# A change to a kernel

A Trainium2 kernel in Tile. Each change is traced through the code before it is run; then its result is given, and at the end why.

## The inputs

From the reference program:

~~~python
D_MODEL = 1024
BATCH = 1
SEQ = 1024
DEPTH = 1
CHUNK = 64
Q_BLOCK = 128
SB_WIDTH = D_MODEL // 2
SB_HEAD_DIM = 64
SB_HEADS = SB_WIDTH // SB_HEAD_DIM
ML_WIDTH = D_MODEL - SB_WIDTH
ML_HEADS = 4
ML_HEAD_DIM = ML_WIDTH // ML_HEADS
MIX_WIDTH = SB_WIDTH + ML_WIDTH
CONV_WIDTH = 4
IN_SIZES = (SB_WIDTH, SB_WIDTH, SB_WIDTH, 2 * ML_WIDTH, ML_WIDTH, ML_WIDTH, ML_HEADS, ML_HEADS)
IN_WIDTH = 3 * SB_WIDTH + 4 * ML_WIDTH + 2 * ML_HEADS
PEER_HEADS = 8
PEER_NKEYS = 128
PEER_EXPERTS = PEER_NKEYS * PEER_NKEYS
PEER_TOPK = 16
PEER_QDIM = 256
PEER_HALF = PEER_QDIM // 2
PEER_TOKEN_BLOCK = 128
N_MOD = 6
EPS = 1e-6
kernel_name = "hybrid_stickbreak_mlstm_peer_adaln"
_drawn_inputs = setup_inputs
def setup_inputs(seed: int = 0) -> dict:
    key = jax.random.key(seed)
    ks = jax.random.split(key, 20)
    nrm = jax.random.normal
    D = D_MODEL
    return {
        "x": nrm(ks[0], (BATCH, SEQ, D), jnp.float32),
        "c": nrm(ks[1], (BATCH, D), jnp.float32),
        "w_ada": nrm(ks[2], (DEPTH, D, N_MOD * D), jnp.float32) * (0.5 * D ** -0.5),
        "b_ada": nrm(ks[3], (DEPTH, N_MOD * D), jnp.float32) * 0.02,
        "g_norm1": 1.0 + 0.02 * nrm(ks[4], (DEPTH, D), jnp.float32),
        "w_in": nrm(ks[5], (DEPTH, D, IN_WIDTH), jnp.float32) * D ** -0.5,
        "b_igate": 0.1 * nrm(ks[6], (DEPTH, ML_HEADS), jnp.float32),
        "b_fgate": 3.0 + 3.0 * jax.random.uniform(ks[7], (DEPTH, ML_HEADS), jnp.float32),
        "conv_w": nrm(ks[8], (DEPTH, CONV_WIDTH, 2 * ML_WIDTH), jnp.float32) * CONV_WIDTH ** -0.5,
        "g_q_sb": 1.0 + 0.02 * nrm(ks[9], (DEPTH, SB_HEAD_DIM), jnp.float32),
        "g_k_sb": 1.0 + 0.02 * nrm(ks[10], (DEPTH, SB_HEAD_DIM), jnp.float32),
        "g_out_sb": 1.0 + 0.02 * nrm(ks[11], (DEPTH, SB_HEADS, SB_HEAD_DIM), jnp.float32),
        "g_out_ml": 1.0 + 0.02 * nrm(ks[12], (DEPTH, ML_HEADS, ML_HEAD_DIM), jnp.float32),
        "w_out": nrm(ks[13], (DEPTH, MIX_WIDTH, D), jnp.float32) * MIX_WIDTH ** -0.5,
        "g_norm2": 1.0 + 0.02 * nrm(ks[14], (DEPTH, D), jnp.float32),
        "w_q_peer": nrm(ks[15], (DEPTH, D, PEER_HEADS * PEER_QDIM), jnp.float32) * D ** -0.5,
        "sub_keys": nrm(ks[16], (DEPTH, PEER_HEADS, 2, PEER_NKEYS, PEER_HALF), jnp.float32) * PEER_HALF ** -0.5,
        "expert_u": nrm(ks[17], (DEPTH, PEER_EXPERTS, D), jnp.float32) * D ** -0.5,
        "expert_v": nrm(ks[18], (DEPTH, PEER_EXPERTS, D), jnp.float32),
    }
def setup_inputs(seed=0):
    import zlib
    import numpy as np
    out = dict(_drawn_inputs(seed))
    spreads = {}
    factors = {'g_norm1': 4.454,
     'b_igate': 200.0,
     'g_q_sb': 7.626,
     'g_k_sb': 7.393,
     'g_out_sb': 50.415,
     'g_out_ml': 81.545,
     'g_norm2': 15.128}
    for name, (base, spread) in spreads.items():
        noise = np.random.default_rng([zlib.crc32(name.encode()), seed]).standard_normal(out[name].shape)
        drawn = base * np.exp(spread * noise) if base else spread * noise
        out[name] = __import__('jax').numpy.asarray(drawn.astype(out[name].dtype))
    for name, factor in factors.items():
        out[name] = (out[name] * factor).astype(out[name].dtype)
    return out
~~~

## The kernel

This version passes the check below. Parts that the changes do not touch are left out, as marked.

~~~python
from contextlib import ExitStack
from itertools import islice
import concourse.bass as bass
import concourse.tile as tile
from concourse import mybir
from concourse.masks import make_identity
F32 = mybir.dt.float32
F32R = mybir.dt.float32r
BF16 = mybir.dt.bfloat16
I32 = mybir.dt.int32
U32 = mybir.dt.uint32
AF = mybir.ActivationFunctionType
ALU = mybir.AluOpType
AX = mybir.AxisListType
P = 128
S = 1024
D = 1024
KB = D // P
H = 512
NT = S // P
ND = 640
G = S - ND
# ... lines 23 to 40 stand in the diff
CNT = [16, 8, 5, 4, 3, 2, 2, 2] + [1] * 8
START = [sum(CNT[:r]) for r in range(17)]
NCAND = START[16]
def woven(*parts):
    live = [[g, 0, n] for g, n in parts]
    while live:
        x = min(live, key=lambda x: x[1] / x[2])
        step = next(x[0], live)
        if step is live:
            live.remove(x)
        else:
            x[1] += step or 1
            yield step
def weave(*parts):
    run(woven(*parts))
def chain(*gs):
    for g in gs:
        yield from g
def weighed(g, weight):
    for _ in g:
        yield weight
def urgent(tc, g, by):
    end = object()
    while True:
        with tc.high_priority(by):
            step = next(g, end)
        if step is end:
            return
        yield step
def run(g):
    for _ in g:
        pass
class Kernel:
    def __init__(self, ctx, tc, a, outs, dbg=None):
        self.ctx, self.tc, self.nc, self.a, self.outs, self.dbg = ctx, tc, tc.nc, a, outs, dbg
    def split(self, src, hi, lo, hi_eng="s", lo_eng="v"):
        nc = self.nc
        if hi_eng == "s":
            nc.scalar.copy(hi, src)
        else:
            nc.vector.tensor_copy(hi, src)
        e = nc.vector if lo_eng == "v" else nc.gpsimd
        e.tensor_sub(lo, src, hi.bitcast(F32))
    def mm3(self, out, sh, sl, mh, ml, start, stop, skip=False):
        mm = self.nc.tensor.matmul
        mm(out, sh, mh, start=start, stop=False, skip_group_check=skip)
        mm(out, sh, ml, start=False, stop=False, skip_group_check=skip)
        mm(out, sl, mh, start=False, stop=stop, skip_group_check=skip)
    def mm(self, out, st, mv, start, stop, skip=False):
# ... lines 90 to 93 left out
    def dump(self, name, ap, sl=None):
        if self.dbg and name in self.dbg:
            dst = self.dbg[name]
            self.nc.sync.dma_start(dst if sl is None else dst[sl], ap)
# ... lines 98 to 130 left out
        for n, shape in (("g1c", [P, KB]), ("g2c", [P, KB]), ("b_ada_c", [P, 48]), ("gq", [P, 1]), ("gk", [P, 1]),
                         ("gsb", [P, 4]), ("gml", [P, 4]), ("convT", [P, KB, 4]), ("bif", [P, 1])):
# ... lines 133 to 173 left out
    def sigmoid(self, out, x, t, mul=False):
# ... lines 175 to 177 left out
        nc.scalar.activation(t, t, AF.Ln, bias=1.0)
        nc.vector.scalar_tensor_tensor(out=t, in0=x, scalar=0.0, in1=t, op0=ALU.min, op1=ALU.subtract)
        if mul:
            nc.scalar.activation(t, t, AF.Exp)
# ... lines 182 to 193 stand in the diff
        nc.vector.tensor_mul(y, y, t)
        return y
    def weights(self, src, name, pool=None):
        w = pool or self.wp
        wh = w.tile([P, KB, 128], F32R, tag="wh", name=f"wh{name}", bufs=2)
        wl = w.tile([P, KB, 128], F32R, tag="wl", name=f"wl{name}", bufs=2)
        for q in range(4):
            ks = slice(2 * q, 2 * q + 2)
            wf = w.tile([P, 2, 128], F32, tag="wf", name=f"wf{name}_{q}", bufs=3)
            self.nc.sync.dma_start(wf, src[:, ks])
            self.split(wf, wh[:, ks], wl[:, ks], "s", "g")
        return wh, wl
    def start(self, hp, st):
        nc, a, pp = self.nc, self.a, self.pp
        xs = st.tile([P, KB, S], F32, tag="xs", name="xs")
        self.hh = hp.tile([P, KB, S], F32R, tag="hh", name="hh")
        self.hl = hp.tile([P, KB, S], F32R, tag="hl", name="hl")
        for f in range(2):
            fs = slice(f * H, f * H + H)
            ms = pp.tile([P, H], F32, tag="z", name=f"msx{f}")
            for k in range(KB):
                nc.sync.dma_start(xs[:, k, fs], a["xT"][:, k, fs])
                sq = st.tile([P, H], F32, tag="sq", name=f"sqx{f}_{k}", bufs=3)
# ... lines 217 to 243 left out
    def feat(self, nb, name, pool=None, tag="mm"):
        wh, wl = self.weights(self.a["w_in"][nb], name, pool)
        for f in range(2):
            fs = slice(f * H, f * H + H)
            ps = self.pp.tile([P, H], F32, tag=tag, name=f"ip{name}_{f}")
# ... lines 249 to 253 left out
        return [w.tile([P, H], F32R, tag=tag + x, name=f"{tag}{x}{name}", bufs=2) for x in "hl"]
# ... lines 255 to 262 left out
    def proj_sb(self, p):
        nc, w, pp = self.nc, self.wk, self.pp
        kv = []
        for isk in (1, 0):
            qk = self.parts("qk"[isk], f"s{p}")
            for f, ps in self.feat(isk * 4 + p, f"{'qk'[isk]}{p}", tag="mm" if p else "Cy"[isk]):
                nm = f"{'qk'[isk]}{p}_{f}"
                sq = w.tile([P, H], F32, tag="sq", name=f"sq{nm}", bufs=1)
                nc.scalar.activation(sq, ps, AF.Square)
                q = w.tile([P, H], F32, tag="kst", name=f"n{nm}", bufs=4)
                nc.scalar.copy(q, ps)
                ms = pp.tile([P, H], F32, tag="mm" if p else "z", name=f"ms{nm}")
# ... lines 275 to 284 left out
    def proj_v(self, nb, name, v, dst):
        nc, w = self.nc, self.wk
        for f, ps in self.feat(nb, name):
            t = w.tile([P, H], F32, tag="kst", name=f"{name}_{f}", bufs=4)
            nc.scalar.copy(t, ps)
            tp = self.pp.tile([P, H], F32, tag="mm", name=f"t{name}_{f}")
# ... lines 291 to 293 left out
            t = w.tile([P, H], F32, tag="kst", name=f"d{name}_{f}", bufs=4)
# ... lines 295 to 299 left out
    def proj_ml(self, h):
        nc, w = self.nc, self.wk
        kv = []
        for isk in (1, 0):
            b = 4 * isk + h
            tail = None
            hi, lo = self.parts("qk"[isk], f"m{h}")
            kv += [hi, lo]
            for f, ps in self.feat(12 + b, f"c{b}"):
                fs = slice(f * H, f * H + H)
                cr = w.tile([P, H + 3], F32, tag="cr", name=f"craw{b}_{f}", bufs=2)
                if f:
                    nc.vector.tensor_copy(cr[:, 0:3], tail)
                else:
                    nc.vector.memset(cr[:, 0:3], 0.0)
                nc.scalar.copy(cr[:, 3:], ps)
                tail = cr[:, H : H + 3]
                ca = w.tile([P, H], F32, tag="kst", name=f"cacc{b}_{f}", bufs=4)
                nc.scalar.activation(ca, cr[:, 0:H], AF.Copy, scale=self.convT[:, b, 0:1])
                for i in range(1, 4):
                    nc.vector.scalar_tensor_tensor(out=ca, in0=cr[:, i : i + H], scalar=self.convT[:, b, i : i + 1],
                                                   in1=ca, op0=ALU.mult, op1=ALU.add)
                t = w.tile([P, H], F32, tag="kst", name=f"csig{b}_{f}", bufs=4)
                self.sigmoid(ca, ca, t, 128.0 ** -0.5 if isk else 1.0)
                self.keep(ca, f, (hi, lo), self.kvm_d[h] if isk else None, self.qm_d[h])
                yield
        v = self.parts("v", f"m{h}")
        yield from self.proj_v(20 + h, f"vm{h}", v, self.kvm_d[h])
        self.kv["m", h] = kv + [x.rearrange("p (i n) -> p i n", n=P) for x in v]
    def proj_o(self, h):
        nc, w = self.nc, self.wk
        for f, ps in self.feat(24 + h, f"o{h}"):
            o = w.tile([P, H], F32, tag="kst", name=f"o{h}_{f}", bufs=4)
            t = w.tile([P, H], F32, tag="kst", name=f"osig{h}_{f}", bufs=4)
# ... lines 334 to 338 left out
        for f, ps in self.feat(28, "g", pool):
            self.nc.scalar.activation(self.graw[:, f * H : f * H + H], ps[0:36], AF.Identity, bias=self.bif[0:36, 0:1])
    def gates(self):
        nc, w, pp, c = self.nc, self.wk, self.pp, self.cp
        sel = w.tile([4, 4, P], F32, tag="sq", name="sel", bufs=1)
# ... lines 344 to 383 left out
        for T in range(1, NT):
# ... lines 385 to 391 left out
    def stick_step(self, c, j, k, q, v):
        nc, w, pp = self.nc, self.ak, self.pp
        mm = nc.tensor.matmul
        t0, width, q0, C, Y, name = c
        nb = (t0 + width) // P
        nm = f"{name}_{j}"
        off = max(0, j * P - t0)
        n = width - off
        diag, first, last = j * P >= t0, j == nb - 1, j == 0
        z = [pp.tile([P, H], F32, tag="z", name=f"z{nm}_{e}")[:, :n] for e in range(2)]
        ts = slice(q0 + off, q0 + width)
# ... lines 403 to 420 left out
        Cl = C[:, :, off:]
        mm(Cl, self.tri_r, Lh, start=first, stop=False, skip_group_check=True)
        mm(Cl, self.tri_r, Ll, start=False, stop=True, skip_group_check=True)
        W = new("W", 2 if len(v) == 2 else 3)
        nc.vector.tensor_sub(W, zs, Cl)
        if not last:
            mm(Cl, self.cot_r, Lh, start=False, stop=False, skip_group_check=True)
            mm(Cl, self.cot_r, Ll, start=False, stop=True, skip_group_check=True)
        nc.scalar.activation(W, W, AF.Exp)
        parts = [W]
        if len(v) == 2:
# ... lines 432 to 471 stand in the diff
        return (q,)
    def stream(self, src, nm):
        got = {}
        def get(j):
            if j not in got:
                got[j] = self.ak.tile([P, 2, P], F32, tag=f"kvr{nm[0]}", name=f"kvr{nm}_{j}", bufs=4)
                self.nc.sync.dma_start(got[j], src[:, j])
            return [(got[j][:, x],) for x in range(2)]
        return get
# ... lines 481 to 488 stand in the diff
        if f:
            q = self.load_q(self.qm_d[h][:, t0 - H : t0 - H + n], nmh, n)
            kv = self.stream(self.kvm_d[h], nmh)
            both = pp.tile([P, 2, 256], F32, tag="mm", name=f"nd{nmh}")
            N, dn = both[:, 0, :n], both[:, 1, :n]
        else:
            kh, kl, qh, ql, vh, vl = self.kv["m", h]
            q = qh, ql
            kv = lambda j: [(kh[:, j * P : (j + 1) * P], kl[:, j * P : (j + 1) * P]), (vh[:, j], vl[:, j])]
            N, dn = [pp.tile([P, H], F32, tag="y", name=f"{x}{nmh}")[:, :n] for x in ("num", "den")]
# ... lines 499 to 501 left out
        for j in range(nb):
# ... lines 503 to 506 left out
            first, last = j == 0, j == nb - 1
# ... lines 508 to 522 left out
            if f:
                v = [new(f"v{x}", f"v{x}{nm}", 2, F32R)[:, 0:P] for x in "hl"]
                self.split(k_v[1][0], *v, "s", "g")
            self.mm3(N[:, live], *v, ph[:, live], pl[:, live], first, last, f)
            nc.tensor.matmul(dn[:, live], self.ones_r, ph[:, live], start=first and not f, stop=False, skip_group_check=f)
            nc.tensor.matmul(dn[:, live], self.ones_r, pl[:, live], start=False, stop=last, skip_group_check=f)
            yield
        enm = new("Wh", f"enm{nmh}")[:, :n]
        nc.sync.dma_start(enm, self.enm_d[h, fs].partition_broadcast(P))
        d = new("W", f"d{nmh}")[:, :n]
        nc.scalar.activation(d, dn, AF.Abs)
        nc.vector.tensor_max(d, d, enm)
        nc.scalar.activation(d, d, AF.Ln)
# ... lines 536 to 575 stand in the diff
                nc.scalar.activation(acc, x1, AF.Square)
# ... lines 577 to 593 stand in the diff
            sh = self.mod[:, 24 + k : 25 + k]
            self.shifted(u, sh, h2[0][:, k], h2[1][:, k])
# ... lines 596 to 609 stand in the diff
    def to_tokens(self, i, src, dst, w):
        nc = self.nc
        nm = f"{dst.name}_{i}"
        tp = self.pp.tile([P, H], F32, tag="mm", name=f"tp{nm}")
        for q in range(4):
            nc.tensor.transpose(tp[:, q * P : (q + 1) * P], src[:, q * P : (q + 1) * P], self.ident)
        tk = w.tile([P, H], F32, tag="rq", name=f"tk{nm}", bufs=2)
        nc.scalar.copy(tk, tp)
# ... lines 618 to 641 stand in the diff
                yield 11
    def best(self, src, top, ix, tag, nm, w):
        v = self.nc.vector
        n = src[0].shape[-1]
        tiles = range(len(src))
        rest = [w.tile([P, n], F32, tag=tag, name=f"{tag}{nm}_{i}", bufs=4) for i in tiles]
        for i in tiles:
            v.max(out=top[i][:, 0:8], in_=src[i])
        for i in tiles:
            v.max_index(ix[i][:, 0:8], top[i][:, 0:8], src[i])
        for i in tiles:
            v.match_replace(out=rest[i], in_to_replace=top[i][:, 0:8], in_values=src[i], imm_value=NEG)
        for i in tiles:
            v.max(out=top[i][:, 8:16], in_=rest[i])
        for i in tiles:
# ... lines 657 to 663 stand in the diff
        ixf = new("ixf", 2, 16)
        v.tensor_copy(ixf, tix)
        i1, i2 = ixf[:, :, 0], ixf[:, :, 1]
        cand = new("cand", NCAND)
        for q in range(5):
            n = CNT[q]
            v.tensor_tensor(out=cand[:, :, START[q] : START[q] + n], in0=s1[:, :, q : q + 1].to_broadcast([P, nt, n]),
                            in1=s2[:, :, 0:n], op=ALU.add)
        v.tensor_tensor(out=cand[:, :, START[5] : START[8]].rearrange("p h (a b) -> p h a b", b=2),
                        in0=s1[:, :, 5:8].unsqueeze(3).to_broadcast([P, nt, 3, 2]),
# ... lines 674 to 678 left out
        tiles = range(nt)
        self.best([cand[:, i] for i in tiles], [bs[:, i] for i in tiles], [bp[:, i] for i in tiles], "mr2", nm, w)
        pos = new("pos", 16, dt=BF16)
# ... lines 682 to 698 left out
        v.tensor_sub(pos, pos, stf)
        e2 = dX
        self.lookup(pos, 1, ALU.is_equal, i2, e2, nm, w)
# ... lines 702 to 711 stand in the diff
        v.tensor_reduce(out=sm, in_=g, axis=AX.X, op=ALU.add)
        v.reciprocal(sm, sm)
        v.tensor_tensor(out=g, in0=g, in1=sm.to_broadcast([P, nt, 16]), op=ALU.mult)
    def lookup(self, pos, row, op, val, out, nm, w):
        nc, v = self.nc, self.nc.vector
        bc = [P, pos.shape[1], 16, 16]
# ... lines 718 to 724 stand in the diff
        nc, a, g = self.nc, self.a, self.gp
        half = T == NH
        n = HALF if half else P
        ns = NSEL * n // P
        h2 = g.tile([P, D], F32, tag="gh2", name=f"gh2_{T}", bufs=1)
        nc.sync.dma_start(h2[0:n], self.h2_d[0:n, T])
        idx = self.idx[:, T].rearrange("p h k -> p (h k)")
        gate = self.gate[:, T].rearrange("p h k -> p (h k)")
        if half:
            nc.sync.dma_start(h2[n:P], self.h2_d[0:n, T])
            ix = g.tile([P, NSEL], I32, tag="gix", name="gix", bufs=1)
            gt = g.tile([P, NSEL], F32, tag="ggt", name="ggt", bufs=1)
            for dst, src in ((ix, idx), (gt, gate)):
                nc.vector.tensor_copy(dst[0:n, 0:ns], src[0:n, 0:ns])
                nc.sync.dma_start(dst[n:P, 0:ns], src[0:n, ns:NSEL])
# ... lines 740 to 746 stand in the diff
                                           accum_out=A[:, k : k + 1])
            yield G_STEP
        self.gelu(A, A)
        nc.vector.tensor_mul(A, A, gate)
# ... lines 751 to 768 stand in the diff
        nc.sync.dma_start(self.outs[0][T * P : T * P + n, :], y[0:n])
    def gelu(self, out, x):
        self.nc.scalar.activation(out, x, AF.Gelu)
    def gathers(self):
        for T in ([NH] if HALF else []) + list(range(NH)):
# ... lines 774 to 788 stand in the diff
        for hf in range(0 if T else (P - ND0) // TB, P // TB):
            st = wb.tile([P, P, TB], F32, tag="wst", name=f"wst{T}_{hf}", bufs=2)
            for q in range(TB // 4):
                ts = slice(TB * hf + 4 * q, TB * hf + 4 * q + 4)
                nm = f"{T}_{hf}_{q}"
                o1 = wb.tile([P, P, 4], BF16, tag="wo1", name=f"wo1_{nm}", bufs=4)
                nc.vector.tensor_tensor(out=o1, in0=self.iota_b, in1=i1[:, ts].unsqueeze(1).to_broadcast([P, P, 4]),
                                        op=ALU.is_equal)
                o2 = wb.tile([P, 4, P], F32, tag="wo2", name=f"wo2_{nm}", bufs=4)
                if q % 8 in ACT_HOT:
                    for t in range(4):
                        nc.scalar.activation(o2[:, t], self.iota, AF.Abs, bias=i2n[:, ts.start + t : ts.start + t + 1])
                    nc.scalar.activation(o2, o2, AF.Relu, scale=-1.0, bias=1.0)
                else:
                    nc.vector.tensor_tensor(out=o2, in0=self.iota.unsqueeze(1).to_broadcast([P, 4, P]),
                                            in1=i2g[:, 0, ts].unsqueeze(2).to_broadcast([P, 4, P]), op=ALU.is_equal)
# ... lines 805 to 811 stand in the diff
                yield 1.8
# ... lines 813 to 819 stand in the diff
        for b in range(NB):
            uf = dn.tile([P, KB, P], F32, tag="uf", name=f"uf{b}", bufs=2)
            nc.sync.dma_start(uf, a["UT"][b])
            uh = dn.tile([P, KB, P], F32R, tag="uh", name=f"uh{b}", bufs=2)
            ul = dn.tile([P, KB, P], F32R, tag="ul", name=f"ul{b}", bufs=2)
            self.split(uf, uh, ul, "s", "g")
            vf = dn.tile([P, D], F32, tag="vf", name=f"vf{b}", bufs=1)
            nc.sync.dma_start(vf, a["V"][b * P : (b + 1) * P, :])
            vh = dn.tile([P, D], F32R, tag="vh", name=f"vh{b}", bufs=GB + 1)
            vl = dn.tile([P, D], F32R, tag="vl", name=f"vl{b}", bufs=GB + 1)
            self.split(vf, vh, vl, "s", "g")
            if b % BB == 0:
                wt = dn.tile([P, ND // TB, BB, TB], F32, tag="dw", name=f"dw{b}", bufs=2)
                nc.sync.dma_start(wt, self.w_d[:, :, b : b + BB].rearrange("g i b t -> i g b t"))
# ... lines 834 to 842 stand in the diff
            gh = dn.tile([P, ND], F32R, tag="dgh", name=f"dgh{b}", bufs=GB + 1)
            gl = dn.tile([P, ND], F32R, tag="dgl", name=f"dgl{b}", bufs=GB + 1)
            self.split(g, gh, gl)
            held.append((vh, vl, gh, gl))
            yield 6
            while len(held) > GB or (held and b == NB - 1):
                self.dense_out(yr, y, held[:GB], b <= GB, b == NB - 1 and len(held) <= GB)
                yield 6 * len(held[:GB])
                held = held[GB:]
        for i in range(KB):
            x1 = dn.tile([P, ND], F32, tag="dg", name=f"dx1_{i}", bufs=3)
            nc.sync.dma_start(x1, self.x1_d[i][:, G:])
            for ys, cs in ((yr[i // 2][:, i % 2], slice(0, NR)), (y[:, i], slice(NR, ND))):
                nc.vector.scalar_tensor_tensor(out=x1[:, cs], in0=ys, scalar=self.mod[:, 40 + i : 41 + i], in1=x1[:, cs],
                                               op0=ALU.mult, op1=ALU.add)
            nc.sync.dma_start(self.outs[1][i * P : (i + 1) * P, :], x1)
    def dense_out(self, yr, y, held, first, last):
        nc = self.nc
        for i in range(KB):
# ... lines 862 to 865 left out
            ps = self.pp.tile([P, H], F32, tag="mm", name=f"dy{i}")[:, : ND - NR]
            for q, (vh, vl, gh, gl) in enumerate(held):
                self.mm3(ps, vh[:, ds], vl[:, ds], gh[:, NR:], gl[:, NR:], q == 0, q == len(held) - 1)
            if first:
                nc.vector.tensor_copy(y[:, i], ps)
            else:
                nc.vector.tensor_add(y[:, i], y[:, i], ps)
    def build(self):
        tc, nc, ctx, a = self.tc, self.nc, self.ctx, self.a
        self.consts()
# ... lines 876 to 882 stand in the diff
        self.x1t_d, self.h2_d = dr.tile([P, 4, D], F32, name="x1t_d"), dr.tile([P, 4, D], F32, name="h2_d")
        self.h2e_d = tiles("h2e_d", KB, [P, ND0])
        self.dm_d, self.enm_d = dr.tile([4, S], F32, name="dm_d"), dr.tile([4, S], F32, name="enm_d")
        self.g2_d = dr.tile([D], F32, name="g2_d")
        self.w_d = dr.tile([ND // TB, P, NB, TB], F32, name="w_d")
        self.pp = pool("ps", 2, space=bass.MemoryType.PSUM)
        self.kv = {}
        with ExitStack() as st:
            open_ = lambda n: st.enter_context(tc.tile_pool(name=n, bufs=1, reuse_waits="tile"))
# ... lines 892 to 898 left out
            self.wp, hp = open_("wp"), open_("hp")
            with tc.tile_pool(name="st", bufs=1, reuse_waits="tile") as self.wk:
                self.start(hp, self.wk)
                self.gates_in(self.wk)
            self.wk = self.ak = open_("wk")
            run(self.proj_sb(0))
# ... lines 905 to 911 stand in the diff
                    weave((chain(*map(self.proj_o, range(4))), 8), (self.mlstm(h, 0), 5), (rest, 1))
        run_in = lambda name, side="left": tc.tile_pool(name=name, bufs=1, side=side, reuse_waits="tile")
        sel = ctx.enter_context(run_in("selp"))
        self.i1 = sel.tile([P, 5, 8, 16], F32, tag="i1", name="i1")
        self.i2 = sel.tile([P, 5, 8, 16], F32, tag="i2", name="i2")
# ... lines 917 to 945 stand in the diff
    return np.concatenate([got[0], got[1].T]).reshape(1, S, D)
def layouts(inputs):
    import numpy as np
# ... lines 949 to 952 left out
    def blocks(w):
        k, n = w.shape
# ... lines 955 to 996 left out
~~~

## The check

Each version is built for the chip and then run in the instruction-level simulator with its race detector on. The run must end, and the outputs must be finite and agree with the reference within bounds. A version can fail by a data race, a semaphore race, a deadlock, NaN or inf, wrong values, a read of memory that it has not written, or a refusal by the build. The simulator fills memory that was never written with NaN and refuses most reads of bytes that still belong to an earlier tile. Tile gives a tile its slot at its first write; tiles of one tag take their slots in the order in which the code first writes them, while other ready work may be reordered; a deadlock over slots is found when the kernel is built.

## Change 1, to the kernel above

~~~diff
--- before.py
+++ after.py
@@ -23,18 +23,21 @@
 NH = G // P
 HALF = G % P
 ND0 = ND - H
-GRP = [(0, ND // 2), (ND // 2, ND // 2)]
+GROUPS = [(0, 512), (512, 256), (768, 256)]
+GRP = [(0, ND - 256), (ND - 256, 256)]
 NR = 256
-UNITS = [(0, 4), (4, 2), (6, 2)]
 TB = 32
 BB = 4
 Y_STEP = 2.5
 Y_BY = 500
 G_STEP = 1.0
-G_FIRST = 60
+X_W = 300
+G_C = (40, 40, 20)
 ACT_HOT = (1, 3, 5, 7)
 NB = 128
 GB = 2
+GU = 4
+SC_TAG = ("mm", "mm", "y")
 EPS = 1e-6
 NEG = -1e30
 NSEL = 128
@@ -182,12 +185,12 @@
             nc.vector.scalar_tensor_tensor(out=out, in0=t, scalar=float(mul), in1=x, op0=ALU.mult, op1=ALU.mult)
         else:
             nc.scalar.activation(out, t, AF.Exp)
-    def rsqrt_wide(self, ms, tag, n=H, pool=None):
+    def rsqrt_wide(self, ms, tag, n=H, pool=None, width=H):
         nc, w = self.nc, pool or self.wk
-        y = w.tile([P, H], F32, tag="rw_y", name=f"rwy{tag}", bufs=2)[:, :n]
+        y = w.tile([P, width], F32, tag="rw_y", name=f"rwy{tag}", bufs=2)[:, :n]
         nc.scalar.activation(y, ms, AF.Ln, bias=self.eps[:, 0:1])
         nc.scalar.activation(y, y, AF.Exp, scale=-0.5)
-        t = w.tile([P, H], F32, tag="rw_t", name=f"rwt{tag}", bufs=1)[:, :n]
+        t = w.tile([P, width], F32, tag="rw_t", name=f"rwt{tag}", bufs=1)[:, :n]
         nc.scalar.activation(t, y, AF.Square)
         nc.vector.scalar_tensor_tensor(out=t, in0=ms, scalar=self.eps[:, 0:1], in1=t, op0=ALU.add, op1=ALU.mult)
         nc.vector.tensor_scalar(out=t, in0=t, scalar1=-0.5, scalar2=1.5, op0=ALU.mult, op1=ALU.add)
@@ -432,40 +435,55 @@
             parts = [new("Wh", 2, F32R), new("Wl", 2, F32R)]
             self.split(W, *parts, "v", "g")
         self.mm(Y[:, :, off:], v, parts, first, last, True)
-    def stick(self, p, u):
-        nc, w, pp = self.nc, self.ak, self.pp
-        s0 = u * H
-        y = w.tile([P, H], F32, tag="yo", name=f"ysb{p}_{u}", bufs=1)
-        if u:
-            q = self.load_q(self.qs_d[p], f"s{p}", H)
-            kv = self.stream(self.kvs_d[p], f"s{p}")
-        else:
-            kh, kl, qh, ql, vh, vl = self.kv["s", p]
-            q = qh, ql
-            kv = lambda j: [(kh[:, j * P : (j + 1) * P], kl[:, j * P : (j + 1) * P]), (vh[:, j], vl[:, j])]
+    def stick(self, p):
+        kh, kl, qh, ql, vh, vl = self.kv["s", p]
+        y = self.ak.tile([P, H], F32, tag="yo", name=f"ysb{p}_0", bufs=1)
         runs = []
-        for t0 in (s0 + 256, s0):
-            C, Y = [pp.tile([P, 2, 256], F32, tag=t, name=f"{t}{p}_{t0}") for t in "Cy"]
-            runs.append((t0, 256, t0 - s0, C, Y, f"{p}_{t0}"))
-        for j in range(4 * u + 3, -1, -1):
-            k, v = kv(j)
+        for t0 in (256, 0):
+            C, Y = [self.pp.tile([P, 2, 256], F32, tag=t, name=f"{t}{p}_{t0}") for t in "Cy"]
+            runs.append((t0, 256, t0, C, Y, f"{p}_{t0}"))
+        for j in range(3, -1, -1):
+            js = slice(j * P, (j + 1) * P)
             for c in runs:
                 if j * P < c[0] + c[1]:
-                    self.stick_step(c, j, k, q, v)
+                    self.stick_step(c, j, (kh[:, js], kl[:, js]), (qh, ql), (vh[:, j], vl[:, j]))
                     yield
-        for t0, n, c0, _, Y, _ in runs:
-            for e in range(2):
-                es = slice(64 * e, 64 * e + 64)
-                nc.scalar.copy(y[es, c0 : c0 + n], Y[es, e])
-        sq = w.tile([P, H], F32, tag="sq", name=f"sqy{p}_{u}", bufs=1)
+        for c in runs:
+            self.stick_out(c, y)
+        self.stick_norm(p, 0, y)
+        yield
+    def sticks(self, pairs, u):
+        t0, n = GROUPS[u]
+        runs = []
+        for p in pairs:
+            C, Y = [self.pp.tile([P, 2, 256], F32, tag=t, name=f"{t}{p}_{t0}") for t in "Cy"]
+            q = self.load_q(self.qs_d[p][:, t0 - H : t0 - H + n], f"s{p}_{u}", n)
+            runs.append(((t0, n, 0, C, Y, f"{p}_{t0}"), q, self.stream(self.kvs_d[p], f"s{p}_{u}")))
+        for j in range((t0 + n) // P - 1, -1, -1):
+            for c, q, kv in runs:
+                k, v = kv(j)
+                self.stick_step(c, j, k, q, v)
+                yield
+        for p, (c, _, _) in zip(pairs, runs):
+            y = self.ak.tile([P, n], F32, tag="yo", name=f"ysb{p}_{u}", bufs=1)
+            self.stick_out(c, y)
+            self.stick_norm(p, u, y)
+            yield
+    def stick_out(self, c, y):
+        _, n, c0, _, Y, _ = c
+        for e in range(2):
+            es = slice(64 * e, 64 * e + 64)
+            self.nc.scalar.copy(y[es, c0 : c0 + n], Y[es, e])
+    def stick_norm(self, p, u, y):
+        nc, w = self.nc, self.ak
+        t0, n = GROUPS[u]
+        sq = w.tile([P, n], F32, tag="sq", name=f"sqy{p}_{u}", bufs=1)
         nc.scalar.activation(sq, y, AF.Square)
-        ms = pp.tile([P, H], F32, tag="z", name=f"msy{p}_{u}")
+        ms = self.pp.tile([P, H], F32, tag="z", name=f"msy{p}_{u}")[:, :n]
         nc.tensor.matmul(ms, self.mean64, sq, start=True, stop=True)
-        r = self.rsqrt_wide(ms, f"y{p}_{u}", H, w)
+        r = self.rsqrt_wide(ms, f"y{p}_{u}", n, w, n)
         nc.vector.scalar_tensor_tensor(out=y, in0=y, scalar=self.gsb[:, p : p + 1], in1=r, op0=ALU.mult, op1=ALU.mult)
-        self.dump("ysb", y, (slice(p * P, (p + 1) * P), slice(s0, s0 + H)))
         nc.sync.dma_start(self.mix_d[u][p], y)
-        yield
     def load_q(self, src, nm, n):
         q = self.ak.tile([P, n], F32, tag=f"q{n}", name=f"qr{nm}", bufs=2)
         self.nc.sync.dma_start(q, src)
@@ -481,8 +499,8 @@
     def mlstm(self, h, u):
         nc, w, pp = self.nc, self.ak, self.pp
         f = u > 0
-        t0, n = UNITS[u][0] * P, UNITS[u][1] * P
-        q0 = 0 if f else t0
+        t0, n = GROUPS[u]
+        q0 = 0
         fs = slice(t0, t0 + n)
         nb = (t0 + n) // P
         nmh = f"m{h}_{u}"
@@ -536,40 +554,40 @@
         nc.scalar.activation(d, d, AF.Exp, scale=-1.0)
         y = new("Wl", f"yml{nmh}")[:, :n]
         nc.vector.tensor_mul(y, N, d)
-        sq = w.tile([P, H], F32, tag="sq", name=f"sqm{nmh}", bufs=1)[:, :n]
+        sq = w.tile([P, n], F32, tag="sq", name=f"sqm{nmh}", bufs=1)
         nc.scalar.activation(sq, y, AF.Square)
         ms = pp.tile([P, H], F32, tag="z", name=f"ms{nmh}")[:, :n]
         nc.tensor.matmul(ms, self.mean128, sq, start=True, stop=True)
-        r = self.rsqrt_wide(ms, nmh, n, w)
+        r = self.rsqrt_wide(ms, nmh, n, w, n)
         nc.vector.scalar_tensor_tensor(out=y, in0=y, scalar=self.gml[:, h : h + 1], in1=r, op0=ALU.mult, op1=ALU.mult)
-        nc.sync.dma_start(self.mix_d[f][4 + h][:, t0 - f * H : t0 - f * H + n], y)
+        nc.sync.dma_start(self.mix_d[u][4 + h], y)
         yield
     def out_proj(self, f, w):
         nc, a, pp = self.nc, self.a, self.pp
-        gl = slice(f * H, f * H + H)
-        mx = [(self.dh if f else w).tile([P, KB, H], F32R, tag=f"big{x}", name=f"mx{x}{f}", bufs=1) for x in "hl"]
+        t0, n = GROUPS[f]
+        gl = slice(t0, t0 + n)
+        mx = [w.tile([P, KB, n], F32R, tag=f"big{x}", name=f"mx{x}{f}", bufs=1) for x in "hl"]
         for k in range(KB):
-            v = w.tile([P, H], F32, tag="kst", name=f"mx{f}_{k}", bufs=4)
+            v = w.tile([P, n], F32, tag="kst", name=f"mx{f}_{k}", bufs=4)
             nc.sync.dma_start(v, self.mix_d[f][k])
             if k >= 4:
-                o = w.tile([P, H], F32, tag="rq", name=f"mo{f}_{k}", bufs=2)
+                o = w.tile([P, n], F32, tag="rq", name=f"mo{f}_{k}", bufs=2)
                 nc.sync.dma_start(o, self.o_d[k - 4][:, gl])
                 nc.vector.tensor_mul(v, v, o)
             self.split(v, mx[0][:, k], mx[1][:, k], "s", "v")
         yield 7
-        acc = w.tile([P, H], F32, tag="acc", name=f"acc{f}", bufs=1)
+        acc = w.tile([P, n], F32, tag="acc", name=f"acc{f}", bufs=1)
         for i in range(KB):
             wt = self.weights(a["w_out"][i], f"wo{f}_{i}", w)
-            ps = pp.tile([P, H], F32, tag="mm", name=f"op{f}_{i}")
+            ps = pp.tile([P, H], F32, tag="mm", name=f"op{f}_{i}")[:, :n]
             self.product(ps, wt, mx)
-            x1 = w.tile([P, H], F32, tag="kst", name=f"xr{f}_{i}", bufs=4)
+            x1 = w.tile([P, n], F32, tag="kst", name=f"xr{f}_{i}", bufs=4)
             nc.sync.dma_start(x1, a["xT"][:, i, gl])
             nc.vector.scalar_tensor_tensor(out=x1, in0=ps, scalar=self.mod[:, 16 + i : 17 + i], in1=x1, op0=ALU.mult,
                                            op1=ALU.add)
             nc.sync.dma_start(self.x1_d[i][:, gl], x1)
-            self.dump("x1T", x1, (slice(i * P, (i + 1) * P), gl))
             if i:
-                sq = w.tile([P, H], F32, tag="sq", name=f"sqh{f}_{i}", bufs=1)
+                sq = w.tile([P, n], F32, tag="sq", name=f"sqh{f}_{i}", bufs=1)
                 nc.scalar.activation(sq, x1, AF.Square)
                 nc.gpsimd.tensor_add(acc, acc, sq)
             else:
@@ -577,17 +595,15 @@
             if not f:
                 self.to_tokens(i, x1, self.x1t_d, w)
             yield 6
-        ms = pp.tile([P, H], F32, tag="mm", name=f"msh{f}")
+        ms = pp.tile([P, H], F32, tag="mm", name=f"msh{f}")[:, :n]
         nc.tensor.matmul(ms, self.mean1024, acc, start=True, stop=True)
-        r = self.rsqrt_wide(ms, f"h{f}", H, w)
+        r = self.rsqrt_wide(ms, f"h{f}", n, w, n)
         if f:
-            h2 = [self.dh.tile([P, KB, ND], F32R, tag=f"big{x}", name=f"dh{x}", bufs=1) for x in "hl"]
-            self.dhh, self.dhl = h2
-            h2 = [x[:, :, ND0:] for x in h2]
+            h2 = self.h2[f]
         else:
-            h2 = [w.tile([P, KB, H], F32R, tag=f"big{x}", name=f"h2{x}", bufs=1) for x in "hl"]
+            h2 = [w.tile([P, KB, n], F32R, tag=f"big{x}", name=f"h2{x}", bufs=1) for x in "hl"]
         for k in range(KB):
-            u = w.tile([P, H], F32, tag="kst", name=f"h2{f}_{k}", bufs=4)
+            u = w.tile([P, n], F32, tag="kst", name=f"h2{f}_{k}", bufs=4)
             nc.sync.dma_start(u, self.x1_d[k][:, gl])
             nc.vector.scalar_tensor_tensor(out=u, in0=u, scalar=self.scol2[:, k : k + 1], in1=r, op0=ALU.mult,
                                            op1=ALU.mult)
@@ -596,14 +612,15 @@
             if not f:
                 nc.vector.tensor_scalar(out=u, in0=u, scalar1=sh, scalar2=None, op0=ALU.add)
                 self.to_tokens(k, u, self.h2_d, w)
-                if ND0:
-                    nc.sync.dma_start(self.h2e_d[k], u[:, G:])
-            elif ND0:
-                e = w.tile([P, ND0], F32, tag="h2e", name=f"h2e{k}", bufs=2)
-                nc.sync.dma_start(e, self.h2e_d[k])
-                self.split(e, self.dhh[:, k, 0:ND0], self.dhl[:, k, 0:ND0], "s", "g")
+                nc.sync.dma_start(self.h2e_d[k], u[:, G:])
             yield 5
         self.h2[f] = h2
+    def early(self, w):
+        for k in range(KB):
+            e = w.tile([P, ND0], F32, tag="sk", name=f"h2e{k}", bufs=2)
+            self.nc.sync.dma_start(e, self.h2e_d[k])
+            self.split(e, self.da[0][:, k, 0:ND0], self.da[1][:, k, 0:ND0], "s", "g")
+        yield 5
     def product(self, ps, wt, x):
         for k in range(KB):
             self.mm3(ps, wt[0][:, k], wt[1][:, k], x[0][:, k], x[1][:, k], k == 0, k == KB - 1)
@@ -618,24 +635,26 @@
         nc.sync.dma_start(dst[:, :, i * P : (i + 1) * P], tk.rearrange("p (q n) -> p q n", n=P))
     def route(self, f, w):
         nc, a, pp = self.nc, self.a, self.pp
+        n = GROUPS[f][1]
+        nt = n // P
         for hp in range(16):
             if hp % 2 == 0:
-                top = w.tile([P, 4, 2, 16], F32, tag="top", name=f"top{f}_{hp}", bufs=2)
-                tix = w.tile([P, 4, 2, 16], U32, tag="tix", name=f"tix{f}_{hp}", bufs=2)
+                top = w.tile([P, nt, 2, 16], F32, tag="top", name=f"top{f}_{hp}", bufs=2)
+                tix = w.tile([P, nt, 2, 16], U32, tag="tix", name=f"tix{f}_{hp}", bufs=2)
             nm = f"{f}_{hp}"
             wt = self.weights(a["w_q"][hp], f"wq{f}_{hp}", w)
             sk = w.tile([P, P], F32, tag="sk", name=f"sk{nm}", bufs=2)
             nc.sync.dma_start(sk, a["skT"][:, hp])
-            ps = pp.tile([P, H], F32, tag="mm", name=f"pq{nm}")
+            ps = pp.tile([P, H], F32, tag="mm", name=f"pq{nm}")[:, :n]
             self.product(ps, wt, self.h2[f])
-            q = w.tile([P, H], F32, tag="rq", name=f"rq{nm}", bufs=2)
+            q = w.tile([P, n], F32, tag="rq", name=f"rq{nm}", bufs=2)
             nc.scalar.copy(q, ps)
-            sc = pp.tile([P, H], F32, tag="mm", name=f"sc{nm}")
-            for i in range(4):
+            sc = pp.tile([P, H], F32, tag=SC_TAG[f], name=f"sc{nm}")
+            for i in range(nt):
                 ts = slice(i * P, (i + 1) * P)
                 nc.tensor.matmul(sc[:, ts], q[:, ts], sk, start=True, stop=True)
-            self.best([sc[:, i * P : (i + 1) * P] for i in range(4)], [top[:, i, hp % 2] for i in range(4)],
-                      [tix[:, i, hp % 2] for i in range(4)], "mr", nm, w)
+            self.best([sc[:, i * P : (i + 1) * P] for i in range(nt)], [top[:, i, hp % 2] for i in range(nt)],
+                      [tix[:, i, hp % 2] for i in range(nt)], "mr", nm, w)
             yield 9
             if hp % 2:
                 self.level2(f, hp // 2, top, tix, w)
@@ -657,7 +676,7 @@
             v.max_index(ix[i][:, 8:16], top[i][:, 8:16], rest[i])
     def level2(self, f, h, top, tix, w):
         nc, v = self.nc, self.nc.vector
-        nt = 4
+        nt = GROUPS[f][1] // P
         nm = f"{f}_{h}"
         new = lambda t, *shape, dt=F32: w.tile([P, nt, *shape], dt, tag=t, name=f"{t}{nm}", bufs=1)
         s1, s2 = top[:, :, 0], top[:, :, 1]
@@ -702,10 +721,11 @@
         if not f:
             v.scalar_tensor_tensor(out=xs, in0=e1, scalar=2.0, in1=e2, op0=ALU.mult, op1=ALU.add)
             v.tensor_copy(self.idx[:, :, h], xs)
-        src, dst = (slice(0, 4), slice(1, 5)) if f else (slice(3, 4), slice(0, 1))
+        src, dst = (slice(0, 2), slice(2 * f - 1, 2 * f + 1)) if f else (slice(3, 4), slice(0, 1))
         v.tensor_copy(self.i2[:, dst, h], e2[:, src])
         v.tensor_scalar(out=self.i1[:, dst, h], in0=e1[:, src], scalar1=1.0 / 64, scalar2=None, op0=ALU.mult)
-        g = self.gate[:, 4 * f : 4 * f + 4, h]
+        T0 = GROUPS[f][0] // P
+        g = self.gate[:, T0 : T0 + nt, h]
         v.tensor_tensor(out=g, in0=bs, in1=bs[:, :, 0:1].to_broadcast([P, nt, 16]), op=ALU.subtract)
         nc.scalar.activation(g, g, AF.Exp)
         sm = new("sm", 1)
@@ -718,7 +738,11 @@
         hit = w.tile(bc, BF16, tag="hit", name=f"hit{nm}_{row}", bufs=1)
         v.tensor_tensor(out=hit, in0=pos.unsqueeze(2).to_broadcast(bc),
                         in1=self.rows[:, row].unsqueeze(1).to_broadcast(bc), op=op)
-        big = w.tile(bc, F32, tag="big", name=f"big{nm}_{row}", bufs=1)
+        if self.gp:
+            big = self.gp.tile([P, D], F32, tag="gu", name=f"big{nm}_{row}", bufs=GU)
+            big = big[:, : pos.shape[1] * 256].rearrange("p (t q k) -> p t q k", q=16, k=16)
+        else:
+            big = w.tile(bc, F32, tag="big", name=f"big{nm}_{row}", bufs=1)
         nc.gpsimd.tensor_tensor(out=big, in0=hit, in1=val.unsqueeze(3).to_broadcast(bc), op=ALU.mult)
         v.tensor_reduce(out=out, in_=big.rearrange("p t q k -> p t k q"), axis=AX.X, op=ALU.add)
     def gather(self, T):
@@ -740,7 +764,7 @@
             idx, gate = ix[:, 0:ns], gt[:, 0:ns]
         A = g.tile([P, NSEL], F32, tag="gA", name=f"gA{T}", bufs=2)[:, 0:ns]
         for k in range(ns):
-            u = g.tile([P, D], F32, tag="gu", name=f"gu{T}_{k}", bufs=4)
+            u = g.tile([P, D], F32, tag="gu", name=f"gu{T}_{k}", bufs=GU)
             nc.gpsimd.indirect_dma_start(out=u, out_offset=None, in_=a["U"],
                                          in_offset=bass.IndirectOffsetOnAxis(ap=idx[:, k : k + 1], axis=0))
             nc.vector.scalar_tensor_tensor(out=u, in0=u, scalar=1.0, in1=h2, op0=ALU.mult, op1=ALU.mult,
@@ -751,18 +775,18 @@
         y = g.tile([P, D], F32, tag="gy", name=f"gy{T}", bufs=1)
         nc.vector.memset(y, 0.0)
         for k in range(ns):
-            vv = g.tile([P, D], F32, tag="gu", name=f"gv{T}_{k}", bufs=4)
+            vv = g.tile([P, D], F32, tag="gu", name=f"gv{T}_{k}", bufs=GU)
             nc.gpsimd.indirect_dma_start(out=vv, out_offset=None, in_=a["V"],
                                          in_offset=bass.IndirectOffsetOnAxis(ap=idx[:, k : k + 1], axis=0))
             nc.vector.scalar_tensor_tensor(out=y, in0=vv, scalar=A[:, k : k + 1], in1=y, op0=ALU.mult, op1=ALU.add)
             yield G_STEP
-        x1 = g.tile([P, D], F32, tag="gu", name=f"gx1_{T}", bufs=4)
+        x1 = g.tile([P, D], F32, tag="gu", name=f"gx1_{T}", bufs=GU)
         if half:
             nc.sync.dma_start(x1[0:n], y[n:P])
             nc.vector.tensor_add(y[0:n], y[0:n], x1[0:n])
-            x1 = g.tile([P, D], F32, tag="gu", name=f"gx2_{T}", bufs=4)
+            x1 = g.tile([P, D], F32, tag="gu", name=f"gx2_{T}", bufs=GU)
         nc.sync.dma_start(x1[0:n], self.x1t_d[0:n, T])
-        g2 = g.tile([P, D], F32, tag="gu", name=f"g2_{T}", bufs=4)
+        g2 = g.tile([P, D], F32, tag="gu", name=f"g2_{T}", bufs=GU)
         nc.sync.dma_start(g2[0:n], self.g2_d.partition_broadcast(n))
         nc.vector.tensor_mul(y[0:n], y[0:n], g2[0:n])
         nc.vector.tensor_add(y[0:n], y[0:n], x1[0:n])
@@ -774,15 +798,15 @@
             yield from self.gather(T)
     def wbuild(self, T, wb):
         nc, pp = self.nc, self.pp
-        tag = "z" if T else "mm"
+        tags = "zC"
         gate = self.gate[:, 3 + T]
         srcs = [x.rearrange("p h k -> p (h k)") for x in (self.i1[:, T], self.i2[:, T], gate)]
-        tp = pp.tile([P, H], F32, tag=tag, name=f"wtp{T}")
+        tp = pp.tile([P, H], F32, tag="z", name=f"wtp{T}")
         for i, src in enumerate(srcs):
             nc.tensor.transpose(tp[:, i * P : (i + 1) * P], src, self.ident)
         i1 = wb.tile([P, P], BF16, tag="wi1", name=f"wi1_{T}")
         nc.vector.tensor_copy(i1, tp[:, 0:P])
-        i2g = (self.gp if T else wb).tile([P, 2, P], F32, tag="gy" if T else "wi2", name=f"wi2_{T}", bufs=1)
+        i2g = wb.tile([P, 2, P], F32, tag="wi2", name=f"wi2_{T}", bufs=1)
         nc.vector.tensor_copy(i2g, tp[:, P : 3 * P].rearrange("p (a b) -> p a b", b=P))
         i2n = wb.tile([P, P], F32, tag="wi3", name=f"wi3_{T}")
         nc.vector.tensor_scalar(out=i2n, in0=i2g[:, 0], scalar1=-1.0, scalar2=None, op0=ALU.mult)
@@ -805,7 +829,7 @@
                 m = wb.tile([P, P, 4], F32, tag="wm", name=f"wm_{nm}", bufs=4)
                 nc.gpsimd.tensor_tensor(out=m, in0=o1, in1=i2g[:, 1, ts].unsqueeze(1).to_broadcast([P, P, 4]),
                                         op=ALU.mult)
-                ps = pp.tile([P, 4, P], F32, tag=tag, name=f"wps{nm}")
+                ps = pp.tile([P, 4, P], F32, tag=tags[q % 2], name=f"wps{nm}")
                 for t in range(4):
                     nc.tensor.matmul(ps[:, t], o2[:, t], m[:, :, t], start=True, stop=True)
                 nc.scalar.copy(st[:, :, 4 * q : 4 * q + 4], ps.rearrange("p t n -> p n t"))
@@ -813,7 +837,6 @@
             nc.sync.dma_start(self.w_d[P // TB * T + hf - (P - ND0) // TB], st)
     def dense(self, dn):
         nc, a, pp = self.nc, self.a, self.pp
-        hh, hl = self.dhh, self.dhl
         yr = [pp.tile([P, 2, NR], F32, tag="Cy"[i % 2], name=f"yr{i}") for i in range(KB // 2)]
         y = dn.tile([P, KB, ND - NR], F32, tag="dy", name="dy", bufs=1)
         held = []
@@ -834,9 +857,10 @@
             g = dn.tile([P, ND], F32, tag="dg", name=f"dg{b}", bufs=3)
             for ci, (c0, n) in enumerate(GRP):
                 cs = slice(c0, c0 + n)
+                hh, hl = (self.da, self.db)[ci]
                 ps = pp.tile([P, H], F32, tag="z", name=f"da{b}_{ci}")[:, :n]
                 for k in range(KB):
-                    self.mm3(ps, uh[:, k], ul[:, k], hh[:, k, cs], hl[:, k, cs], k == 0, k == KB - 1)
+                    self.mm3(ps, uh[:, k], ul[:, k], hh[:, k], hl[:, k], k == 0, k == KB - 1)
                 nc.scalar.activation(g[:, cs], ps, AF.Gelu)
             g3 = g.rearrange("p (g t) -> p g t", t=TB)
             nc.vector.tensor_mul(g3, g3, wt[:, :, b % BB])
@@ -876,7 +900,7 @@
         pool = lambda n, b, **kw: ctx.enter_context(tc.tile_pool(name=n, bufs=b, **kw))
         dr = pool("dr", 1, space=bass.MemoryType.DRAM)
         tiles = lambda nm, n, shape: [dr.tile(shape, F32, name=f"{nm}{i}") for i in range(n)]
-        self.o_d, self.mix_d = tiles("o_d", 4, [P, S]), [tiles(f"mix_d{f}_", KB, [P, H]) for f in range(2)]
+        self.o_d, self.mix_d = tiles("o_d", 4, [P, S]), [tiles(f"mix_d{f}_", KB, [P, g[1]]) for f, g in enumerate(GROUPS)]
         self.kvs_d, self.kvm_d = tiles("kvs_d", 4, [P, NT, 2, P]), tiles("kvm_d", 4, [P, NT, 2, P])
         self.qs_d, self.qm_d = tiles("qs_d", 4, [P, H]), tiles("qm_d", 4, [P, H])
         self.x1_d = tiles("x1_d", KB, [P, S])
@@ -905,7 +929,7 @@
             self.gates()
             rest = self.mod_rest(self.wk)
             for h in range(4):
-                weave((self.proj_ml(h), 6), (self.stick(h, 0), 7))
+                weave((self.proj_ml(h), 6), (self.stick(h), 7))
                 if h < 3:
                     weave((self.proj_sb(h + 1), 6), (self.mlstm(h, 0), 5), (islice(rest, 11), 11))
                 else:
@@ -917,29 +941,44 @@
         self.idx = sel.tile([P, 4, 8, 16], I32, tag="idx", name="idx")
         self.gate = sel.tile([P, NT, 8, 16], F32, tag="gate", name="gate")
         self.h2 = {}
-        def first():
-            with run_in("wk0") as w:
-                yield from chain(self.out_proj(0, w), self.route(0, w))
-            if ND0:
-                with run_in("wb0") as w:
-                    yield from self.wbuild(0, w)
-        def second():
+        self.gp = None
+        left = lambda n: ctx.enter_context(run_in(n))
+        def queries(u):
+            m = lambda hs: chain(*(self.mlstm(h, u) for h in hs))
+            n = sum(GROUPS[u]) // P
+            return chain(*(woven((self.sticks(hs, u), 2 * n + 2), (m(hs), 2 * n + 2)) for hs in ((0, 1), (2, 3))))
+        def later():
             with run_in("ak3", "right") as self.ak:
-                y = lambda p: (self.stick(p, 1), 15)
-                m = lambda h: (chain(self.mlstm(h, 1), self.mlstm(h, 2)), 16)
-                yield from urgent(tc, weighed(chain(woven(y(0)), *(woven(y(p), m(p - 1)) for p in (1, 2, 3)), woven(m(3))), Y_STEP), Y_BY)
-        weave((first(), 1), (second(), 1))
-        self.dh = ctx.enter_context(run_in("dh"))
-        self.gp = ctx.enter_context(run_in("gp"))
+                for u in (1, 2):
+                    yield from urgent(tc, weighed(queries(u), 1), Y_BY)
+                    yield None
+        def upto(g):
+            for x in g:
+                if x is None:
+                    return
+                yield x
+        def select(f, *more):
+            with run_in(f"wk{f}") as w:
+                for m in more:
+                    yield from m(w)
+                yield from chain(self.out_proj(f, w), self.route(f, w))
+        ys = later()
+        weave((select(0), X_W), (upto(ys), 32))
+        self.da = [left("dha").tile([P, KB, ND - 256], F32R, tag=f"da{x}", name=f"da{x}", bufs=1) for x in "hl"]
+        self.gp = left("gp")
         gathers = self.gathers()
-        def third():
-            with run_in("wk1", "right") as w:
-                yield from chain(self.out_proj(1, w), self.route(1, w))
-            with run_in("wb", "right") as w:
-                yield from chain(*(self.wbuild(T, w) for T in range(1, 5)))
-        weave((third(), 600), (islice(gathers, G_FIRST), G_FIRST * G_STEP))
+        some = lambda n: (islice(gathers, n), n)
+        self.h2[1] = [x[:, :, ND0:] for x in self.da]
+        weave((select(1, self.early), X_W), (upto(ys), 40), some(G_C[0]))
+        run(ys)
+        self.db = [left("dhb").tile([P, KB, 256], F32R, tag=f"db{x}", name=f"db{x}", bufs=1) for x in "hl"]
+        self.h2[2] = self.db
+        with run_in("wb", "right") as wb:
+            wbs = lambda *ts: chain(*(self.wbuild(T, wb) for T in ts))
+            weave((urgent(tc, select(2), Y_BY), X_W), (wbs(0, 1, 2), 96 * 1.8), some(G_C[1]))
+            weave((urgent(tc, wbs(3, 4), Y_BY), 64 * 1.8), some(G_C[2]))
         with run_in("dn", "right") as dn:
-            weave((self.dense(dn), NB * 12), (gathers, G_STEP * (2 * NSEL * G // P - G_FIRST)))
+            weave((self.dense(dn), NB * 12), (gathers, G_STEP * (2 * NSEL * NH - sum(G_C))))
 OUTS = [((S - ND, D), "float32"), ((D, ND), "float32")]
 def assemble(got):
     import numpy as np
~~~

### Trace

1. Hunks in order.
- Constants: `GROUPS` (512, 256, 256 tokens), `GRP = [(0,384),(384,256)]`, `GU`, `SC_TAG`, `G_C`. G = 384, NH = 3, HALF = 0, ND0 = 128.
- `rsqrt_wide`: `rw_y` and `rw_t` sized by `width`.
- `stick` split into `stick`, `sticks`, `stick_out`, `stick_norm`: PSUM `C`, `y`, `z`; SBUF `q256`, `kvrs`, `yo`; `mix_d[u]`.
- `mlstm`, `out_proj`, `route`, `level2`: width n per group; `h2 = self.h2[f]`; `sc` on `SC_TAG[f]`; new `i1`, `i2`, `gate` slices.
- `early`: fills `da[:, k, 0:128]` under tag `sk`.
- `lookup`: `big` moves to the gathers' `gu` tag once `gp` exists.
- `gather`: `bufs=GU`, still 4.
- `wbuild`: PSUM tags `z` and `C`; `i2g` in `wb`.
- `dense`: reads `da` and `db`.
- `build`: `mix_d` shapes, new schedule and pool order.

2. Index coverage. `level2` writes `i1`/`i2` slot 0 (f=0, source tile 3), slots 1:3 (f=1) and 3:5 (f=2). `gate` gets tiles 0:4, 4:6, 6:8. `wbuild(T)` reads `i1[:, T]` and `gate[:, 3+T]`. T=0,1,2 need gate 3,4,5, written by `select(0)` and `select(1)` in earlier weaves. T=3,4 are traced after `select(2)`. Every read has a writer traced earlier.

3. Dense columns. `da` holds 384 columns, tokens 384..767. `early` writes 0:128 from `h2e_d = u[:, G:]`, 128 wide, and `out_proj(1)` writes 128:384 through `self.h2[1]`. `db` holds tokens 768..1023. `ps[:, :384]` fp32 is 1536 bytes, inside one 2 KiB bank, and the moving size 384 is under 512. `g[:, 0:384]` and `g[:, 384:640]` line up with `x1_d[i][:, G:]`.

4. Queries. `sticks` loads `qs_d[p][:, 0:256]` for u=1 and `[:, 256:512]` for u=2, with `q0 = 0`. For u=1, nb = 6. At j=5, off = 640−512 = 128 and `first` holds; at j=4, off = 0; at j=0, `last` holds. `stick_out` with c0 = 0 writes `y[es, 0:256]` for both halves, so all 128 partitions are written before `Square`. `mix_d[u]` is `[P,256]` and matches. In `mlstm`, the old `q0` for f=0 was t0 = 0, so it keeps its value.

5. Is the trace order of producers before consumers kept? `ys` yields weight 1 until u=1 ends, then `None`, at which `upto` returns. `weave` runs each part to exhaustion. So all of `mix_d[1]` is traced before `select(1)`, and `mix_d[2]` before `select(2)`. `urgent` ends on its own `end` object and `weighed` yields 1, so no early `None` arrives. `run(ys)` closes `ak3` before `wb` opens on the right side. The pool nesting per side holds: `wk0` closes before `dha`, `wk1` before `dhb`.

6. Does the tag `q256` have enough slots? `load_q` uses `tag=f"q{n}"`, `bufs=2`, in `self.ak`. In the old code the stick query used n = H, tag `q512`, and only `mlstm` used `q256`. Now n = 256 for both. One `woven` group for pair (0,1) takes tiles of `q256` as follows: qs0 and qs1 from `sticks`, which stay live over all steps from j=5 to j=0, and qm0 and then qm1 from `mlstm`. That is three tiles for two slots.

7. The weave by hand, both weights 2·6+2 = 14, ties going to the first part.
- Step a: `sticks` writes qs0 (slot A) and qs1 (slot B), then runs `stick_step` p0, j=5.
- Step b: `mlstm(0,1)` writes qm0. It must wait for the release of qs0 or qs1, whose last reader is the score step at j=0. It then traces its j=0 work.
- Step c: `stick_step` p1, j=5. Step d: `mlstm` j=1. The two alternate from there.
Waiting alone is no deadlock, because independent work may be reordered. It is a deadlock only if a later stick step is tied behind a tile of `mlstm` that needs qm0.

8. Such ties, by tag. The printed `mlstm` tail uses `new("Wh", ...)`, `new("W", ...)` and `new("Wl", ...)`; `stick_step` uses `new("W", ...)` in the same `self.ak`. The bodies of both `new` helpers are left out, so equal tags are not certain.
- Position of the tail: `mlstm(0,1)` yields 6 steps plus the tail, so the tail is its 7th step. It comes after the 7th stick step, p0 at j=2, and before steps 8 to 12.
- The tail writes PSUM `ms = pp.tile(..., tag="z", name=f"ms{nmh}")` by a matmul on `sq`. `sq` comes from `y = N·d`, and N accumulates products of scores that need qm0.
- The 8th stick step writes `z = [pp.tile(..., tag="z", ...)]` in the same pool `pp`. Tiles of one tag are first written in code order, so these come after `ms`.

9. The cycle, from printed lines only: qm0 needs a `q256` slot. The slot is released after the stick steps at j=0 (steps 11 and 12), which slice the query through `ts`. Those steps need `z` tiles ordered after `ms` of `mlstm(0,1)`. `ms` needs N, and N needs qm0. Both slots are held by qs0 and qs1, each with readers left at j ≤ 1 after step 7. The write order qs0, qs1, qm0 is fixed by the code, so no schedule gives qm0 a slot earlier. The loop is closed, and it is a slot deadlock of the kind found at build. The lines of `mlstm` that read `q` are left out; `q` is loaded for the score product, and no other query source exists in the f branch.

10. `kvrs`, 4 slots, is now shared by two streams (`nm[0] = "s"`). aside, each tile is read within its own step, so the four slots should suffice.

11. PSUM `C` and `y`: two slots each, taken by the two runs. `mlstm` f uses `mm`, one slot held long, leaving one for `select`, as far as the printed tags show. `SC_TAG[2] = "y"` is used after the queries end and before `yr`. `wbuild` uses `C` tiles of 4·128·4 = 2048 bytes, one bank each.

12. `big` on `gu`: `[:, :512]` of 1024 columns for nt = 2, written by GpSimd from SBUF operands and read by `tensor_reduce` at once. A gather step writes and consumes its `u` within one yield. The tail of `gather` holds two tiles without a yield. Four slots suffice. `select(0)` runs with `gp = None` and keeps the old tile.

13. SBUF space. During the third group, `da` takes 24 KiB and `gp` about 25 KiB, alongside `wk1` and `ak3`. In the dense phase, `da` plus `db` take 40 KiB, the same as the old `dh`. The sizes of the `ak3` tiles are left out, so the total cannot be formed.

14. Weighing. Indices, shapes and write-before-read order close in steps 2 to 5. The cycle in step 9 arises in the first woven pair of u=1, on every schedule, and is met at build before any value is computed. A space refusal is possible but is not shown by the printed lines. The forecast is a deadlock over the two `q256` slots.

Verdict before the run: it deadlocks (chance of passing: 10 in 100).

### Result

The version deadlocked.

~~~text
DeadlockException: Deadlock detected!
Tile qrm0_1_5016 (needed by I-5017, InstDMACopy from kernel.py::489) is waiting for a slot of tag 'q256' of pool 'ak3' (bufs=2); all of that tag's slots are held by qrs0_1_4927, qrs1_1_4931.
Tile kvrm0_1_4_5725 (needed by I-5726, InstDMACopy from kernel.py::496) is waiting for a slot of tag 'kvrm' of pool 'ak3' (bufs=4); all of that tag's slots are held by kvrm0_1_0_5021, kvrm0_1_1_5243, kvrm0_1_2_5467, kvrm0_1_3_5632.
Tile Dm0_1_2_5471 (needed by I-5472, InstActivation from kernel.py::535) is waiting for a slot of tag 'mzs' of pool 'ak3' (bufs=2); all of that tag's slots are held by Dm0_1_0_5025, Dm0_1_1_5247.
Tile vhm0_1_2_5480 (needed by I-5482, InstTensorCopy from kernel.py::82) is waiting for a slot of tag 'mvh' of pool 'ak3' (bufs=2); all of that tag's slots are held by vhm0_1_0_5034, vhm0_1_1_5256.
Tile sk0_2_6121 (needed by I-6122, InstDMACopy from kernel.py::647) is waiting for a slot of tag 'sk' of pool 'wk0' (bufs=2); all of that tag's slots are held by sk0_0_5824, sk0_1_5922.
Tile dmbm2_1_7667 (needed by I-7668, InstDMACopy from kernel.py::519) is waiting for a slot of tag 'mdmb' of pool 'ak3' (bufs=2); all of that tag's slots are held by dmbm0_1_5019, dmbm1_1_6284.
Tile enmm2_1_8337 (needed by I-8338, InstDMACopy from kernel.py::549) is waiting for a slot of tag 'mWh' of pool 'ak3' (bufs=2); all of that tag's slots are held by enmm0_1_6078, enmm1_1_7457.
Tile kvrs1_1_3_5778 (needed by I-5779, InstDMACopy from kernel.py::496) is waiting for a slot of tag 'kvrs' of pool 'ak3' (bufs=4); all of that tag's slots are held by kvrs0_1_3_5684, kvrs0_1_4_5381, kvrs1_1_4_5574, kvrs1_1_5_5101.
Tile xr0_5_5366 (needed by I-5367, InstDMACopy from kernel.py::585) is waiting for a slot of tag 'kst' of pool 'wk0' (bufs=4); all of that tag's slots are held by xr0_1_5086, xr0_2_5170, xr0_3_5228, xr0_4_5308.
[cut]
~~~

## Trying a fix

Steps 6 to 9 found this fault: `qrm0_1` waits for `q256` of pool `ak3` (`bufs=2`), held by `qrs0_1` and `qrs1_1`. The message is cut. The repair must give the query of `mlstm` slots apart from those of `sticks`; only `load_q` names that tag.

~~~diff
--- before.py
+++ after.py
@@ -486,5 +486,5 @@
         nc.sync.dma_start(self.mix_d[u][p], y)
     def load_q(self, src, nm, n):
-        q = self.ak.tile([P, n], F32, tag=f"q{n}", name=f"qr{nm}", bufs=2)
+        q = self.ak.tile([P, n], F32, tag=f"q{nm[0]}{n}", name=f"qr{nm}", bufs=2)
         self.nc.sync.dma_start(q, src)
         return (q,)
~~~

Tag `qs256` holds the two queries of a pair, and `qm256` the one of the running `mlstm` with a spare. The next pair waits only for steps already traced. The four slots take 4 KiB per partition, against 6 KiB for the old `q512` and `q256`. The other printed waits look like followers of the first. A second cycle over `z` or `mm`, or the unknown space total of step 13, remains possible, but a pass is likelier. Chance of passing: 77 in 100.

The patched version passed the check.

The pass confirms that separate query tags remove the deadlock. It does not prove the edge through `z` and `ms` in steps 8 and 9. `kvrs1_1_5` is still held, so the stall came before the eighth stick step. "only `load_q` names that tag" holds for printed lines; left-out ones were not seen. The patch cures the fault, gives up nothing of the change, and the patched version was not run on a chip.

## Why change 1 failed

The rules come from the check: a tile gets its slot at its first write, and tiles of one tag are first written in code order. A query that is written third under a tag with two slots, while both are still held, must therefore wait, and the wait is fatal once the holders' remaining steps sit behind it.

The stick path was caught already behind the first step of `mlstm(0,1)`, likely on PSUM tag `z`; the lines of that step are left out. `ms` of `mlstm(0,1)`, traced ahead of the `z` tiles of stick steps 8 to 12, would close the cycle too, but later.

Before the change the stick query had width H and so its own tag, `q512`. The pair of streams that now holds two queries at once did not exist either.

On a chip. The build stops while the instructions are being ordered, so no program exists and nothing reaches a chip.

The trace in hindsight. Step 9 says "from printed lines only", which is false, since it rests on left-out lines that read `q`. Steps 6 and 7 decided it, and they hold: three `q256` tiles for two slots, with qm0 written third.

The closing edge through `z` and `ms` in steps 8 and 9 is not named in the printed message, and the trace missed that the stall comes earlier: stick step 2, which reads `kvrs1_1_5`, had not released its tile. Step 11 rested on left-out tags and step 13 on left-out tile shapes. On step 8's doubt over shared `new` tags, the message shows that the `mlstm` tag for `Wh` is `mWh`; the tag that `stick_step` uses is not printed.

The patched version splits the query tag and keeps the rest of the change. Its pass settles, for this check, the space doubt of step 13 and the four `kvrs` slots of step 10.

To carry over. When a change alters a size or name from which a pool tag is built, or puts more streams into one weave, recompute the tag strings and count the tiles live at once against `bufs`. If the count exceeds it, test whether the holders' remaining steps sit behind the waiter, through a shared tag, a data dependency or any other order that must be kept.
